# A change to a kernel

A Trainium2 kernel in raw Bass. Each change is traced through the code before it is run; then its result is given, and at the end why.

## The inputs

From the reference program:

~~~python
D_MODEL = 1024
BATCH = 1
SEQ = 512
DEPTH = 1
D_MIX = D_MODEL
ATTN_HEAD_DIM = 64
ATTN_HEADS = (D_MIX // 2) // ATTN_HEAD_DIM
ATTN_KV_HEADS = 2
ATTN_WIDTH = ATTN_HEADS * ATTN_HEAD_DIM
ATTN_KV_WIDTH = ATTN_KV_HEADS * ATTN_HEAD_DIM
WINDOW = 128
BLOCK = 128
ROPE_THETA = 10000.0
GLA_HEADS = 4
GLA_WIDTH = D_MIX - ATTN_WIDTH
GLA_DV = GLA_WIDTH // GLA_HEADS
GLA_DK = GLA_DV // 2
GLA_QK_WIDTH = GLA_HEADS * GLA_DK
GLA_GATE_RANK = 16
GLA_GATE_TAU = 16.0
GLA_CHUNK = 64
D_FF = 2816
PLE_DIM = 256
EPS = 1e-6
IN_SIZES = (ATTN_WIDTH, ATTN_KV_WIDTH, ATTN_KV_WIDTH,
            GLA_QK_WIDTH, GLA_QK_WIDTH, GLA_WIDTH, GLA_GATE_RANK, GLA_WIDTH)
D_IN = sum(IN_SIZES)
DEPTH_2 = 2
CHUNK = 64
Q_BLOCK = 128
ROPE_THETA_2 = 500000.0
ROPE_FRACTION = 4
NORM_EPS = 1e-6
N_MIXERS = 2
DIFF_HEAD_DIM = 64
DIFF_HEADS = D_MODEL // (2 * DIFF_HEAD_DIM)
DIFF_V_DIM = 2 * DIFF_HEAD_DIM
DSA_HEAD_DIM = 64
DSA_HEADS = D_MODEL // DSA_HEAD_DIM
DSA_Q_RANK = D_MODEL // 4
def setup_inputs(seed=0):
    out = dict(first_inputs(seed))
    for name, value in second_inputs(seed + 1).items():
        if name != "x":
            out[name + "_2"] = value
    return out
def setup_inputs(seed=0):
    import zlib
    import numpy as np
    out = dict(_drawn_inputs(seed))
    spreads = {}
    factors = {'q_norm': 7.131,
     'k_norm': 6.378,
     'attn_sinks': 7.237,
     'gla_b_gate': 2.745,
     'ple_gate_norm': 4.716,
     'norm_mix_2': 2.681,
     'norm_mlp_2': 2.733,
     'diff_q_norm_2': 5.074,
     'diff_k_norm_2': 5.011,
     'diff_lam_k1_2': 6.801,
     'diff_subln_2': 4.07,
     'dsa_cq_norm_2': 7.723,
     'dsa_q_norm_2': 8.0,
     'dsa_k_norm_2': 8.0}
    for name, (base, spread) in spreads.items():
        noise = np.random.default_rng([zlib.crc32(name.encode()), seed]).standard_normal(out[name].shape)
        drawn = base * np.exp(spread * noise) if base else spread * noise
        out[name] = __import__('jax').numpy.asarray(drawn.astype(out[name].dtype))
    for name, factor in factors.items():
        out[name] = (out[name] * factor).astype(out[name].dtype)
    return out
~~~

## The kernel

This version passes the check below. Parts that the changes do not touch are left out, as marked.

~~~python
from contextlib import ExitStack
import math
import numpy as np
import concourse.bass as bass
from concourse import mybir
F32 = mybir.dt.float32
F32R = mybir.dt.float32r
BF16 = mybir.dt.bfloat16
I32 = mybir.dt.int32
U8 = mybir.dt.uint8
ALU = mybir.AluOpType
ACT = mybir.ActivationFunctionType
AX = mybir.AxisListType
P = 128
D = 1024
S = 512
KT = D // P
NT = S // P
BC = 256
EPS = 1e-6
BIG = 1e30
HD = 64
F1 = 2816
F2 = 4096
GROUPS1 = [8, 8, 6]
GROUPS2 = [8, 8, 8, 8]
TOPK = 128
LAM_INIT = 0.8 - 0.6 * math.exp(0.0)
# ... lines 29 to 35 stand in the diff
    72, 73, 74, 75, 76, 77, 78, 79, 80, 82, 84, 85, 86)
G_ROWS = 87
NORM_GAIN = [G_FFN1, G_MIX, G_FFN2, G_PLEG, G_MIX0, G_MLP0, G_MIX1, G_MLP1]
def constants():
# ... lines 40 to 65 left out
    first = np.where(kj < P, -BIG, band).astype(np.float32)
# ... lines 67 to 72 left out
    half = np.zeros((P, 2, P), np.float32)
# ... lines 74 to 97 left out
def program(nc, io, out):
# ... lines 99 to 101 left out
    with ctx:
# ... lines 103 to 105 left out
        def sem(name):
            if name not in sems:
                sems[name] = ctx.enter_context(nc.semaphore(name))
            return sems[name]
# ... lines 110 to 125 left out
        xg2_hi, xg2_lo, h2_hi, h2_lo, free_x2, free_h2 = h_hi, h_lo, xg_hi, xg_lo, free_h, free_x
# ... lines 127 to 139 left out
        rs_sq = sb("rs_sq", [P, P])
# ... lines 141 to 148 left out
        gcol = sb("gcol", [P, 8])
        ident = sb("ident", [P, P])
# ... lines 151 to 157 left out
        eps = sb("eps", [P, 1])
        one = sb("one", [P, 1])
        sm = sb("sm", [P, 96])
# ... lines 161 to 166 stand in the diff
        TILES = {"gq": 5, "gla": 4, "dq": 8, "dk": 8, "sua": 4, "sub": 4, "cq": 2, "kx": 1, "sk": 8, "sq": 8}
        def use(name, kind, v=0):
            if name in ("a2", "a3"):
                per = {"_oc": KT, "_hi": 0}.get(kind, KT * NT)
                return sem("pairs" + kind), v + (per if name == "a3" else 0)
            users = {"_hi": ("gla", "sua", "sub", "cq"), "_rot": ("gq",), "_sin": ("gq",), "_cos": ("gq",),
                     "_out": ("gq", "gla", "sua", "sub", "cq")}.get(kind, tuple(TILES))
            each = {"_rms": lambda n: 1, "_rs": lambda n: 1, "_sq": lambda n: (TILES[n] + 1) // 2,
                    "_msq": lambda n: (TILES[n] + 1) // 2}.get(kind, TILES.get)
            return sem("norm" + kind), v + sum(each(n) for n in users[:users.index(name)])
        SHARED = ("sua", "sub")
# ... lines 178 to 186 left out
        def load(e, c, j, src, nk=KT, cols=BC):
            if c >= 2 or not isinstance(j, int):
                e.wait_ge(sem("lo_done"), 2 * j + (c - 1))
            dst = w_raw[:, c % 2, :].rearrange("p (k f) -> p k f", f=BC)[:, 0:nk, 0:cols]
            e.dma_start(dst, src).then_inc(sem(f"landed{c % 2}"), 16)
# ... lines 192 to 195 left out
        def hi(e, c, j=0):
# ... lines 197 to 202 left out
            e.activation(w_hi[:, c % 2, 0:n], w_raw[:, c % 2, 0:n], ACT.Copy).then_inc(sem("hi_done"), 1)
# ... lines 204 to 210 left out
        def hi_part(e, c, q):
# ... lines 212 to 215 left out
            ins = e.activation(w_hi[:, c % 2, cols], w_raw[:, c % 2, cols], ACT.Copy)
            ins.then_inc(sem("hi_done") if q == 3 else sem("hi_part"), 1)
        def lo_part(e, c, q):
# ... lines 219 to 223 left out
            ins = e.tensor_tensor(w_lo[:, c % 2, cols], w_raw[:, c % 2, cols], w_hi[:, c % 2, cols].bitcast(F32),
                                  ALU.subtract)
            if q == 3:
                ins.then_inc(sem("lo_done"), 1)
# ... lines 228 to 260 left out
        p0 = [b[:, :, :] for b in (buf_c, buf_d)]
# ... lines 262 to 291 left out
        widx = sm[:, 32:64].rearrange("p (n h) -> p n h", n=NT)
        no_sinks = sm[:, 88:96]
        top8 = sm[:, 80:88]
        GN = {
            "gq": dict(tiles=[(aq[:, t, :], t, t, gcol[:, 0:1]) for t in range(4)] + [(ak, 4, 4, gains[:, G_KN:G_KN + 1])],
                       pairs=[aq[:, 0:2, :], aq[:, 2:4, :], ak.unsqueeze(1)], sel=0),
            "dq": dict(tiles=[(q2[:, t, :], q2[:, t, :], t, gcol[:, 1:2]) for t in range(KT)], sel=0,
# ... lines 299 to 308 left out
            "sua": dict(tiles=[(q2[:, t, :], t, t, gcol[:, 3:4]) for t in range(4)], sel=1,
                        pairs=[q2[:, 2 * i:2 * i + 2, :] for i in range(2)]),
            "sub": dict(tiles=[(q2[:, 4 + t, :], 4 + t, t, gcol[:, 3:4]) for t in range(4)], sel=1,
                        pairs=[q2[:, 4 + 2 * i:6 + 2 * i, :] for i in range(2)]),
            "cq": dict(tiles=[(cq[:, t, :], t, 0, gains[:, G_CQ + t:G_CQ + t + 1]) for t in range(2)], sel=2, pairs=[cq]),
        }
        def squares(name, i):
            if name == "sq":
# ... lines 317 to 323 stand in the diff
            return bank[6 + i % 2]
        def xg(p):
            return (xg_hi, xg_lo) if p < 4 else (xg2_hi, xg2_lo)
        def hidden(p):
# ... lines 328 to 333 left out
        def _(sp):
# ... lines 335 to 337 left out
            sp.dma_start(ident[:], io["c_ident"]).then_inc(sem("const_a"), 16)
# ... lines 339 to 345 left out
            def row(r, src):
# ... lines 347 to 351 left out
            for g, name in ((G_MIX, "mix_norm"), (G_FFN2, "ffn2_norm"), (G_PLEG, "ple_gate_norm"), (G_PLE, "ple_norm"),
                            (G_GLA, "gla_out_norm"), (G_SUB, "diff_subln_2"), (G_CQ, "dsa_cq_norm_2"), (G_BG, "gla_b_gate")):
                row(g, as_rows(io[name]))
# ... lines 355 to 357 left out
            for g, name in ((G_QN, "q_norm"), (G_KN, "k_norm"), (G_DQ, "diff_q_norm_2"), (G_DK, "diff_k_norm_2"),
                            (G_SQ, "dsa_q_norm_2"), (G_SK, "dsa_k_norm_2")):
                for half in range(2):
                    n_rows += 1
                    sp.dma_start(stack[g:g + 1, HD * half:HD * half + HD], io[name]).then_inc(sem("gain_rows"), 16)
            for g, names in ((G_LQ, ("diff_lam_q1_2", "diff_lam_q2_2")), (G_LK, ("diff_lam_k1_2", "diff_lam_k2_2"))):
                for half in range(2):
                    n_rows += 1
                    sp.dma_start(stack[g:g + 1, HD * half:HD * half + HD], io[names[half]]).then_inc(sem("gain_rows"), 16)
# ... lines 367 to 516 left out
        def _(pe):
            def mm(out, lhsT, rhs, start=True, stop=True):
                return pe.matmul(out, lhsT, rhs, start=start, stop=stop)
# ... lines 520 to 541 left out
            def tok_part(c, m, width, per_bank, after=None, a=(xg_hi, xg_lo), mid=None):
                for t in range(NT):
                    dst = two(c, m + t // per_bank)[:, (t % per_bank) * width:(t % per_bank + 1) * width]
                    ts = slice(t * P, (t + 1) * P)
# ... lines 546 to 592 left out
            def gn_stat(name, i):
                d = GN[name]
                pe.wait_ge(*((sem("q_sq"), i + 1) if name == "sq" else use(name, "_sq", i + 1)))
                if i == 0 and use(name, "_rms")[1]:
# ... lines 597 to 606 stand in the diff
                if i >= 2:
                    pe.wait_ge(*use("gq", "_sin", i - 1))
                mm(bank[4 + i % 2], rot[:], buf_a[:, i % 2, :]).then_inc(use("gq", "_rot")[0], 1)
            def gn_step(name, i, rope=False):
                idx = GN[name]["tiles"][i][2]
                if i == 0:
                    pe.wait_ge(*use(name, "_rs", 1))
                    if name in SHARED:
                        pe.wait_ge(sem("rs_shared"), SHARED.index(name) + 1)
# ... lines 616 to 620 left out
                dst = spread_bank(i)
                mm(dst, spread[:, idx * P:(idx + 1) * P], rs_hi[:]).then_inc(use(name, "_bc")[0], 1)
                if rope and i >= 1:
                    rotate(i - 1)
            def rope_turn(r):
# ... lines 626 to 628 left out
                mm(bank[5], rot[:], buf_a[:, r % 2, :]).then_inc(sem("rope_rot"), 1)
            pe.wait_ge(sem("const_a"), 16)
            pe.wait_ge(sem("gain_ffn1"), 16)
            pe.transpose(bank[7][:, 0:KT], sin_t[0:KT, 0:P], ident[0:KT, 0:KT]).then_inc(sem("gains_t"), 1)
            for n in range(NT):
                pe.wait_ge(sem(f"x_in{n}"), 16)
                for k in range(KT):
                    if (n, k) == (0, KT - 1):
                        pe.wait_ge(sem("gains_c"), 1)
                    last = pe.transpose(bank[k][:, n * P:(n + 1) * P], arena[:, n * D + k * P:n * D + (k + 1) * P], ident[:])
                    if n == NT - 1:
                        last.then_inc(sem("x_tr"), 1)
            def all_gains(g):
# ... lines 642 to 644 left out
                pe.transpose(bank[7][:, 0:G_ROWS], cos_t[0:G_ROWS, 0:P], ident[0:G_ROWS, 0:G_ROWS]).then_inc(sem("gains_t"), 1)
# ... lines 646 to 661 left out
            def setup(g):
# ... lines 663 to 665 left out
                mm(bank[7], mean[0:1, :], arena[0:1, 1024:1536]).then_inc(sem("pos_mm"), 1)
# ... lines 667 to 669 left out
                mm(bank[6][:, 8:16], mean[0:8, :], sm[0:8, 66:74]).then_inc(sem("lam_mm"), 1)
# ... lines 671 to 686 left out
            for m in range(2):
                mm(bank[6 + m], wgu[:, m * P:(m + 1) * P], glr).then_inc(sem("gate_mm"), 1)
# ... lines 689 to 693 left out
            def a1_scores(u):
# ... lines 695 to 697 left out
                for half in range(2):
                    dst = bank[a1_bank(u) + half]
# ... lines 700 to 704 left out
                for b in range(2):
                    n = 2 * (u % 2) + b
                    for half in range(2):
                        hs = slice(HD * half, HD * half + HD)
                        keys = ak if half == kv else ak_swap
                        first = P if n == 0 else 0
# ... lines 711 to 759 left out
            def gla_level(l):
                pe.wait_ge(sem("gla_k"), FORMED.index(l) + 1)
                pe.wait_ge(sem("gla_q"), (2, 4, 5, 7, 8, 9, 10)[FORMED.index(l)])
# ... lines 763 to 819 left out
            def wout(name, p, waits, first=0):
# ... lines 821 to 841 left out
            def embed_down(g):
                if g == 1:
                    pe.wait_ge(sem("emb_ssq"), 7)
                    mm(bank[5], mean[:], emb_sum).then_inc(sem("emb_ms"), 1)
                    pe.wait_ge(sem("pos_f32"), 1)
                    mm(bank[7], mean[0:1, :], pos_row).then_inc(sem("pos_mm"), 1)
# ... lines 848 to 903 left out
            def pairs_attention(name, dsa, early=False):
                units = MASK_UNITS if dsa else PAIR_UNITS
                def score_bank(u, cc):
                    return bank[2 * ((u + 1) % 2) + cc]
                def scores(u):
# ... lines 909 to 924 left out
                    for cc in range(2):
                        dst = score_bank(u, cc)
# ... lines 927 to 931 left out
                def transposes(u):
                    g, n = units[u]
                    pe.wait_ge(*use(name, "_exp" if dsa else "_prob", u + 1))
                    if dsa:
                        if u >= 1:
                            pe.wait_ge(*use(name, "_ptc", u))
                        else:
                            pe.wait_ge(sem("n0_ptc"), 2)
                        for cc in range(2):
                            for J in range(n + 1):
                                last = pe.transpose(bank[4 + cc][:, J * P:(J + 1) * P],
                                                    probs3(u, cc, n)[:, J * P:(J + 1) * P], ident[:])
                    else:
                        if u >= 2:
                            pe.wait_ge(*use(name, "_ptc", u - 1))
                        for J in range(n + 1):
                            last = pe.transpose(bank[4 + u % 2][:, J * P:(J + 1) * P],
                                                free_x2[:, 6 + u % 2, J * P:(J + 1) * P], ident[:])
                    last.then_inc(use(name, "_t")[0], 1)
                def values(u):
                    g, n = units[u]
                    pe.wait_ge(*use(name, "_ptc", u + 1))
                    if dsa and u == 0:
                        pe.wait_ge(sem("n0_oc"), 1)
                    elif dsa and u % NT == 0:
                        pe.wait_ge(sem("a3_raw"), u // NT)
                    elif u % NT == 0 and u >= 2 * NT:
                        pe.wait_ge(*use(name, "_oc", u // NT - 1))
                    for J in range(n + 1):
                        for cc in range(2 if dsa else 1):
                            if dsa:
                                dst = bank[6][HD * cc:HD * cc + HD, u % NT * P:(u % NT + 1) * P]
# ... lines 964 to 970 stand in the diff
                        pe.wait_ge(sem("n0_oc"), 2)
                    else:
                        pe.wait_ge(sem("a3_rows"), q)
                    pe.wait_ge(sem("a3_recip"), q + 1)
                    for i in range(8):
                        cc = i % 2
                        last = mm(bank[7][HD * cc:HD * cc + HD, i // 2 * P:(i // 2 + 1) * P],
                                  recip3[:, q % 2, i:i + 1].to_broadcast([P, HD]), ident[:])
# ... lines 979 to 982 left out
                scores(1)
                if dsa:
                    first_values(1)
# ... lines 986 to 1000 stand in the diff
                    pairs_attention("a2", False, early=True)
            tok_blk(c + 11, mid=lambda t: rope_turn(3) if t == 3 else None, a=xg(4), after=first_pair)
            pe.wait_ge(sem("evac"), c + 12)
# ... lines 1004 to 1012 left out
            gn_stat("sub", 0)
            pe.wait_ge(*use("a2", "_oc", 7))
            gn_step("sua", 0)
            gn_stat("sub", 1)
            gn_step("sua", 1)
            gn_step("sua", 2)
            begin(at["wout2"])
            for k in range(4):
                pe.wait_ge(*use("sua", "_out", k + 1))
                wout2_half(0, (k,))
                if k == 0:
                    gn_step("sua", 3)
            begin(at["wout2"] + 1)
            wout2_half(1, (0, 1))
            gn_step("sub", 0)
            wout2_half(1, (2,))
            gn_step("sub", 1)
            wout2_half(1, (3,))
            gn_step("sub", 2)
            for k in range(4, KT):
                pe.wait_ge(*use("sub", "_out", k - 3))
# ... lines 1034 to 1101 left out
            def first_scores(h):
# ... lines 1103 to 1105 left out
                else:
                    pe.wait_ge(sem("rs_q"), 1)
# ... lines 1108 to 1133 left out
            def in_v(b, i):
# ... lines 1135 to 1144 left out
                if j == 10:
                    pe.wait_ge(*use("sq", "_rms", 1))
                    pe.transpose(bank[4][:, P:2 * P], rs_sq[:], ident[:]).then_inc(sem("rs_t"), 1)
# ... lines 1148 to 1172 left out
            def last_blocks(c, waits):
# ... lines 1174 to 1197 left out
                for t in range(NT):
                    dst = last_bank(c + 3, t)[:, 0:BC]
                    ts = slice(t * P, (t + 1) * P)
# ... lines 1201 to 1216 left out
        def _(act):
            def a(out_, in_, f, **kw):
                return act.activation(out_, in_, f, **kw)
            def fin(p, t):
                a(xg(p)[0][:, t, :], x_res[:, t, :], ACT.Copy, scale=ngain(p, t)).then_inc(sem("xg_hi_done"), 1)
# ... lines 1222 to 1231 left out
            def ffn(name, groups, p, gated, p_next, between=None, before_down=None):
                stats(p)
                for g, tiles in enumerate(groups):
                    c, h0, s0 = at[name, g, "up"], hcount[0], scount[0]
                    hcount[0] += tiles // 2
                    def gated_pair(j, first=False):
# ... lines 1238 to 1244 left out
                        a(hidden(p)[0][:, bass.ds(2 * j, 2), :], buf_d[:], ACT.Copy).then_inc(sem("h_hi_done"), 1)
                        hi(act, c + 3, j)
                    def square_pair(j, first=False):
                        if first:
                            hi(act, c + 2, j)
                        for s_ in range(2):
                            act.wait_ge(sem("hmul"), 2 * j + (h0 + s_ + 1))
                            a(hidden(p)[0][:, bass.ds(4 * j + 2 * s_, 2), :], buf_d[:], ACT.Copy).then_inc(sem("h_hi_done"), 1)
                            if s_ or not first:
                                hi(act, c + 2 + s_, j)
                    pair, n_pairs = (gated_pair, tiles // 2) if gated else (square_pair, tiles // 4)
                    if g == 0:
                        pair(0, first=True)
# ... lines 1258 to 1272 left out
            def sqrt_table():
                a(sm[:, 70:71], eps[:], ACT.Sqrt)
            def gn_square(name, i):
                src = GN[name]["pairs"][i]
                if name not in ("sua", "sub") and use(name, "_msq", i)[1]:
                    act.wait_ge(*use(name, "_msq", i))
                a(squares(name, i)[:, 0:src.shape[1], :], src, ACT.Square).then_inc(use(name, "_sq")[0], 1)
            def gn_rms(name):
# ... lines 1281 to 1287 stand in the diff
                    last = a(rs_hi[0:16, n * P:(n + 1) * P], rs_part[32 * n:32 * n + 16, 0, :], ACT.Copy)
                last.then_inc(sem("rs_shared"), 1)
            def gn_split(name, dst):
                for i, (z, o, idx, g) in enumerate(GN[name]["tiles"]):
                    act.wait_ge(*use(name, "_nrm", i + 1))
                    a(dst[:, o, :], scaled(name, i), ACT.Copy).then_inc(use(name, "_hi")[0], 1)
# ... lines 1294 to 1297 left out
            def setup(g):
# ... lines 1299 to 1301 left out
                a(sm[:, 74:76], bank[6][:, 0:2], ACT.Exp).then_inc(sem("lam_exp"), 1)
                tables(0)
            act.wait_ge(sem("memsets"), 1)
            a(sm[:, 70:71], eps[:], ACT.Copy)
# ... lines 1306 to 1316 left out
            def a1_exp(u):
                so = 16 * (u % 2)
# ... lines 1319 to 1321 left out
                for i in range(4):
                    a(a1_p(u)[:, i // 2, (i % 2) * 256:(i % 2 + 1) * 256],
                      bank[a1_bank(u) + i // 2][:, (i % 2) * 256:(i % 2 + 1) * 256], ACT.Exp,
                      bias=sm[:, so + 4 + i:so + 5 + i], accum_out=sm[:, so + 8 + i:so + 9 + i])
                a(sm[:, so + 12:so + 16], sm[:, so + 12:so + 16], ACT.Exp).then_inc(sem("a1_exp"), 1)
# ... lines 1327 to 1333 left out
            for i in range(9):
# ... lines 1335 to 1338 left out
                if i == 4:
# ... lines 1340 to 1344 left out
                    a(buf_c[:], buf_c[:], ACT.Ln, bias=one[:]).then_inc(sem("gate_ln"), 1)
# ... lines 1346 to 1363 left out
            def a1_ptc(h):
# ... lines 1365 to 1367 left out
                a(free_x[:, 6 + 2 * (h % 2):8 + 2 * (h % 2), :], psum[:, 4:6, :], ACT.Copy).then_inc(sem("a1_ptc"), 1)
            def a1_hi(t):
                act.wait_ge(sem("a1_pv"), 2 * t + 2)
                a(h_hi[:, t, :], bank[6 + t % 2], ACT.Copy).then_inc(sem("a1_hi"), 1)
# ... lines 1372 to 1382 left out
            for hp in range(2):
                act.wait_ge(sem("gla_x"), hp + 1)
                a(cross_of[:, hp, :, 0:4 * P], psum[:, 4 + 2 * hp:6 + 2 * hp, :], ACT.Copy).then_inc(sem("gla_xc"), 1)
            act.wait_ge(sem("gla_x"), 3)
            a(cross_of[:, :, :, 4 * P:6 * P].rearrange("p m h x -> p h m x"),
              psum[:, 2:4, :].rearrange("p h (m x) -> p h m x", m=2), ACT.Copy).then_inc(sem("gla_xc"), 1)
# ... lines 1389 to 1409 left out
            def embed_down(g):
                if g == 0:
                    act.wait_ge(sem("p_tr"), 2)
                    a(p_hi[:], psum[:, 6:8, :], ACT.Copy).then_inc(sem("p_hi"), 1)
                if g == 1:
                    act.wait_ge(sem("emb_ms"), 1)
                    a(emb_rms, bank[5], ACT.Sqrt, bias=eps[:]).then_inc(sem("emb_rms"), 1)
            def embed(g):
                if g == 0:
                    c = at["proj"]
                    act.wait_ge(sem("ssq_done"), 21)
                    for t in range(KT):
# ... lines 1422 to 1429 left out
                        a(emb[:, t, :], emb_bank(t), ACT.Copy).then_inc(done, 1)
# ... lines 1431 to 1452 left out
            def v_last():
                act.wait_ge(sem("pe_blk"), c + 12)
                for t in (2, 3):
                    last = a(v2[:, t, 3 * BC:4 * BC], two(c + 11, 1)[:, (t % 2) * BC:(t % 2 + 1) * BC], ACT.Copy,
                             scale=rstd_tok[:, t:t + 1])
                last.then_inc(sem("v_half"), 1)
# ... lines 1459 to 1465 stand in the diff
                    for cc in range(2):
                        g, n = units[u]
                        row = probs3(u, cc, n) if dsa else free_h2[:, 8 + cc, 0:w] if u == 0 else free_x2[:, 2 * (u % 3) + cc, 0:w]
                        last = a(row, bank[2 * ((u + 1) % 2) + cc][:, 0:w], ACT.Exp,
                                 scale=rs_q[:, n, 2 * g + cc:2 * g + cc + 1] if dsa else 1.0,
                                 bias=sm[:, so + cc:so + cc + 1],
                                 accum_out=sums3[:, u // NT % 2, 2 * (u % NT) + cc:2 * (u % NT) + cc + 1] if dsa else
                                 sm[:, so + 2 + cc:so + 3 + cc])
                    last.then_inc(use(name, "_exp")[0], 1)
# ... lines 1475 to 1486 stand in the diff
                        act.wait_ge(sem("a3_raw"), g + 1)
                        n, g0 = 1 + g // 2, 4 * (g % 2)
                        a(h2_hi[:, g0:g0 + 4, n * P:(n + 1) * P], buf_c[:, g % 2, :].rearrange("p (a q) -> p a q", q=P),
                          ACT.Copy).then_inc(use(name, "_hi")[0], 1)
                    else:
                        act.wait_ge(*use(name, "_pv", 4 * (g + 1)))
                        a(q2[:, g, :], bank[6 + g % 2], ACT.Copy).then_inc(use(name, "_oc")[0], 1)
                        if g == KT - 1:
                            gn_spread_hi("sua")
                        if g % 2:
                            act.wait_ge(*use(name, "_oc", g + 1))
                            gn_square(("sua", "sub")[g // 4], g // 2 % 2)
                exp(0)
                if dsa:
                    v_copies(c + 11, 3 * BC, (2, 3))
                else:
# ... lines 1503 to 1511 stand in the diff
                        act.wait_ge(sem("a3_spread"), u // NT + 1)
                        a(buf_d[:, u // NT % 2, :], bank[7], ACT.Copy).then_inc(sem("a3_rows"), 1)
                    if dsa and u == 0:
# ... lines 1515 to 1521 left out
                if not dsa:
                    gn_rms("sua")
                out_tile(len(units) // NT - 1)
            pairs_attention("a2", False)
            gn_rms("sub")
            gn_split("sua", h2_hi)
            gn_spread_hi("sub")
            gn_split("sub", h2_hi)
# ... lines 1530 to 1540 left out
            def up_copies(b, n, dst, done=0, between=None):
                for t in range(n):
# ... lines 1543 to 1546 left out
                    a(dst[:, t, :], pair_bank(b, t), ACT.Copy).then_inc(sem("up_copied") if t < n - 1 else sem("evac"), 1)
# ... lines 1548 to 1576 left out
            def uq_tile(t):
# ... lines 1578 to 1581 left out
                ins = a(sq_sq[:, t, :], pair_bank(c + 7, t), ACT.Square)
                if t % 2:
                    ins.then_inc(sem("q_sq"), 1)
                ins = a(q2[:, t, :], pair_bank(c + 7, t), ACT.Copy, scale=gcol[:, 2:3])
                ins.then_inc(sem("up_copied") if t < KT - 1 else sem("evac"), 1)
            for t in range(KT):
# ... lines 1588 to 1591 left out
                if t == 3:
                    act.wait_ge(sem(f"landed{(c + 8) % 2}"), 16 * ((c + 8) // 2 + 1))
                    act.wait_ge(sem("pe_blk"), c + 7)
                    a(w_hi[:, (c + 8) % 2, 0:KT * BC // 2], w_raw[:, (c + 8) % 2, 0:KT * BC // 2],
                      ACT.Copy).then_inc(sem("hi_done"), 1)
                if t == 4:
                    gn_rms("sk")
            def first_exp(h):
                act.wait_ge(sem("n0_m"), h + 1)
                for cc in range(2):
                    for g in range(4):
                        i, part = 4 * cc + g, slice(g * P, (g + 1) * P)
                        head = 2 * (4 * h + g) + cc
                        last = a(p0[h][:, cc, part], bank0(h)[:, cc, part], ACT.Exp, scale=rs_q[:, 0, head:head + 1],
                                 bias=sm0[:, 3 * h, i:i + 1], accum_out=sm0[:, 3 * h + 1, i:i + 1])
                last.then_inc(sem("n0_exp"), 1)
            def first_ptc(h):
                act.wait_ge(sem("n0_t"), h + 1)
                a(pt0[h], bank0(h), ACT.Copy).then_inc(sem("n0_ptc"), 1)
            def first_out(h):
                act.wait_ge(sem("n0_pv"), h + 1)
                a(h2_hi[:, 4 * h:4 * h + 4, 0:P], bank[6 + h].rearrange("p (a q) -> p a q", q=P),
                  ACT.Copy).then_inc(sem("n0_hi"), 1)
# ... lines 1615 to 1630 left out
            for i in range(2):
                act.wait_ge(sem("base_tr"), i + 1)
                a(arena[:, 0:4096].rearrange("p (n d) -> p n d", n=NT)[:, 2 * i:2 * i + 2, S + BC:D],
                  bank[4 + i].rearrange("p (n c) -> p n c", c=BC), ACT.Copy).then_inc(sem("y_base"), 1)
            for n in range(NT):
                act.wait_ge(sem("y_tr"), n + 1)
                a(arena[:, n * D:n * D + S], bank[4 + n], ACT.Copy).then_inc(sem("y_half"), 1)
        @block.vector
        def _(dve):
            chain = [0]
            def link(ins):
                chain[0] += 1
                ins.then_inc(sem("dve_chain"), 1)
                dve.wait_ge(sem("dve_chain"), chain[0])
            def tt(o, x, y, op):
                return dve.tensor_tensor(o, x, y, op)
            def stt(o, x, s_, y, op0, op1):
                return dve.scalar_tensor_tensor(out=o, in0=x, scalar=s_, in1=y, op0=op0, op1=op1)
            def ts(o, x, s1, s2, op0, op1=None):
                if op1 is None:
                    return dve.tensor_scalar(o, x, s1, None, op0)
                return dve.tensor_scalar(o, x, s1, s2, op0, op1)
# ... lines 1653 to 1689 left out
            def ffn(name, groups, p, gated, scale, p_next, between=None, before_down=None, in_down=None):
                hid_hi, hid_lo = hidden(p)
                stats(p)
                for g, tiles in enumerate(groups):
                    c, h0, s0 = at[name, g, "up"], hcount[0], scount[0]
                    hcount[0] += tiles // 2
                    def gated_pair(j, first=False):
# ... lines 1697 to 1700 left out
                        dve.wait_ge(sem("silu"), j + (s0 + 1))
# ... lines 1702 to 1706 left out
                    def square_pair(j, first=False):
                        if first:
                            lo(dve, c + 2, j)
                        for s_ in range(2):
                            evac_scaled(c + s_, buf_b, j)
                            dve.wait_ge(sem("evac"), 2 * j + (c + s_ + 1))
                            stt(buf_d[:], buf_b[:], 0.0, buf_b[:], ALU.max, ALU.mult).then_inc(sem("hmul"), 1)
# ... lines 1714 to 1737 left out
            def gn_rsqrt(name):
                dve.wait_ge(*use(name, "_rms", 1))
                link(dve.reciprocal(rs_sq[:], rs_sq[:]))
                ins = dve.tensor_copy(rs_part[:, 0, :], rs_sq[:])
                if name in SHARED:
                    ins.then_inc(sem("rs_rounded"), 1)
                    dve.wait_ge(sem("rs_rounded"), SHARED.index(name) + 1)
# ... lines 1745 to 1752 left out
            def gn_scale(name, i):
                z, o, idx, g = GN[name]["tiles"][i]
                dve.wait_ge(*use(name, "_bc", i + 1))
                o = scaled(name, i) if isinstance(o, int) else o
                if g is None:
                    ins = tt(o, spread_bank(i), z, ALU.mult)
                else:
                    ins = stt(o, spread_bank(i), g, z, ALU.mult, ALU.mult)
                ins.then_inc(use(name, "_nrm")[0], 1)
# ... lines 1762 to 1790 left out
                tiles = GN[name]["tiles"]
# ... lines 1792 to 1803 left out
            def angles(k):
# ... lines 1805 to 1817 left out
                ts(cos_t[:], cos_t[:], -1.0, math.pi / 2, ALU.mult, ALU.add).then_inc(sem("angles"), 1)
            def setup(g):
# ... lines 1820 to 1831 left out
                ts(sm[0:8, 66:74], ident[0:8, 0:8], gains[0:8, G_SINK:G_SINK + 1], None, ALU.mult).then_inc(sem("lam_prod"), 1)
            dve.memset(eps[:], EPS).then_inc(sem("memsets"), 1)
# ... lines 1834 to 1883 left out
            stt(buf_c[:], buf_a[:], -1.0, buf_a[:], ALU.mult, ALU.max).then_inc(sem("gate_abs"), 1)
# ... lines 1885 to 1904 left out
            def gla_keys(l):
                dve.wait_ge(sem("gla_e"), (2, 4, 5, 8, 9, 10, 11)[FORMED.index(l)])
# ... lines 1907 to 1938 left out
            def a1_max(h):
                so = 16 * (h % 2)
# ... lines 1941 to 1947 left out
                tt(sm[:, so + 12:so + 16].rearrange("p (a b) -> p a b", b=2), low, sink, ALU.subtract).then_inc(sem("a1_m"), 1)
            def a1_norm(h):
                so = 16 * (h % 2)
# ... lines 1951 to 1954 left out
                tt(pv, pv, sm[:, so + 8:so + 12].unsqueeze(2).to_broadcast([P, 4, 2 * P]), ALU.mult).then_inc(sem("a1_prob"), 1)
# ... lines 1956 to 1973 left out
            def gla_acc(l):
                pair = PAIR[l]
                dve.wait_ge(sem("gla_s"), 3 + USED.index(l))
                dve.wait_ge(sem("gla_acc"), 2 + USED.index(l))
# ... lines 1978 to 2009 left out
            for h in range(4):
# ... lines 2011 to 2013 left out
                stt(gla_o[:, h, :], bank[4 + h], gains[:, G_GLA:G_GLA + 1], gog[:, h, :], ALU.mult, ALU.mult).then_inc(sem("gla_oc"), 1)
# ... lines 2015 to 2040 left out
            for i in range(4):
# ... lines 2042 to 2044 left out
                link(tt(ei, ei, si, ALU.mult))
                for t in (2 * i, 2 * i + 1):
                    tt(x_res[:, t, :], x_res[:, t, :], emb[:, t, :], ALU.add).then_inc(sem("ple_x"), 1)
# ... lines 2048 to 2061 left out
            for i in range(4):
                evac_scaled(c + 4 + i, k2[:, 2 * i:2 * i + 2, :])
                lo(dve, c + 6 + i)
                for t in (range(4), range(4, 8), (), ())[i]:
                    gn_scale("dq", t)
                if i in (1, 2):
                    rope(i - 1)
            gn_rsqrt("dk")
            for i in range(3):
                evac_tok(c + 8 + i, v2, i * BC)
                lo(dve, c + 10 + i)
                for t in (range(4), range(4, 8), ())[i]:
                    gn_scale("dk", t)
                if i == 1:
                    rope(2)
            def v_last():
                dve.wait_ge(sem("pe_blk"), c + 12)
                for t in (0, 1):
                    last = ts(v2[:, t, 3 * BC:4 * BC], two(c + 11, 0)[:, t * BC:(t + 1) * BC], rstd_tok[:, t:t + 1], None, ALU.mult)
                last.then_inc(sem("evac"), 1)
            def pairs_attention(name, dsa, between=None, early=False):
# ... lines 2083 to 2089 stand in the diff
                        link(ins)
# ... lines 2091 to 2106 stand in the diff
                def divide(q):
                    dve.wait_ge(*use(name, "_pv", NT * q + 4))
                    dve.wait_ge(sem("a3_rows"), q + 1)
                    if q >= 2:
# ... lines 2111 to 2125 left out
                for u, (g, n) in enumerate(units):
# ... lines 2127 to 2130 left out
                    if u + 2 < len(units):
# ... lines 2132 to 2155 left out
            def score_row(n):
                row = index_score[n]
                return (row, row[:, 1, P:2 * P]) if n == 3 else (row[:, 0:(n + 1) * P], row[:, n * P:(n + 1) * P])
            def index_sum(n, between=None):
                w = (n + 1) * P
                sc, last = score_row(n)
                for hh in range(8):
                    u = 8 * (n - 1) + hh
                    dve.wait_ge(sem("dot_relu"), u + 1)
                    if hh == 0:
                        ts(sc, halves(n, buf_c[:, u % 2, 0:w]), widx[:, n, 0:1], None, ALU.mult).then_inc(sem("dot_acc"), 1)
                    else:
                        dve.wait_ge(sem("dot_acc"), u)
                        stt(sc, halves(n, buf_c[:, u % 2, 0:w]), widx[:, n, hh:hh + 1], sc, ALU.mult, ALU.add).then_inc(sem("dot_acc"), 1)
# ... lines 2170 to 2245 left out
            dve.reciprocal(rs_q[:], bank[4][:, P:2 * P].rearrange("p (n r) -> p n r", r=32)[:, :, 0:16]).then_inc(sem("rs_q"), 1)
            take(2, 2)
            def first_max(h):
                dve.wait_ge(sem("n0_s"), h + 1)
                if h == 0:
                    dve.wait_ge(sem("rs_q"), 1)
# ... lines 2252 to 2256 left out
            def first_norm(h):
# ... lines 2258 to 2260 left out
                tt(heads8(p0[h]), heads8(p0[h]), r.unsqueeze(2).to_broadcast([P, 8, P]), ALU.mult).then_inc(sem("n0_prob"), 1)
# ... lines 2262 to 2297 left out
            def y_last(t):
                dve.wait_ge(sem("y_mm"), t + 1)
                tt(y[:, t, S + BC:D], last_bank(NB - 1, t)[:, 0:BC], y[:, t, S + BC:D], ALU.add).then_inc(sem("y_last"), 1)
# ... lines 2301 to 2308 left out
        def _(pool):
            def add_squares(ready, done, r0, d0, dst):
                for t in range(1, KT):
                    pool.wait_ge(sem(ready), r0 + t + 1)
                    if t == 1:
                        ins = pool.tensor_tensor(dst, sq[:, 0, :], sq[:, 1, :], ALU.add)
                    else:
                        pool.wait_ge(sem(done), d0 + t - 1)
                        ins = pool.tensor_tensor(dst, dst, sq[:, t % 2, :], ALU.add)
                    ins.then_inc(sem(done), 1)
# ... lines 2319 to 2391 left out
~~~

## The check

Each version is built for the chip and then run in the instruction-level simulator with its race detector on. The run must end, and the outputs must be finite and agree with the reference within bounds. A version can fail by a data race, a semaphore race, a deadlock, NaN or inf, wrong values, a read of memory that it has not written, or a refusal by the build. The simulator fills memory that was never written with NaN and refuses most reads of bytes that still belong to an earlier tile.

## Change 1, to the kernel above

~~~diff
--- before.py
+++ after.py
@@ -29,7 +29,7 @@
 LEVELS = [64, 32, 16, 8, 4, 2, 1]
 TWO_PI = 2 * math.pi
 ROUND = 1.5 * 2.0 ** 23
-PAIR_UNITS = [(g, n) for g in range(KT) for n in (3, 1, 2, 0)]
+PAIR_UNITS = [(g, n) for g in range(KT) for n in (3, 2, 1, 0)]
 MASK_UNITS = [(g, n) for n in range(1, NT) for g in range(KT)]
 G_FFN1, G_MIX, G_FFN2, G_PLEG, G_PLE, G_MIX0, G_MLP0, G_MIX1, G_MLP1 = range(0, 72, 8)
 G_QN, G_KN, G_GLA, G_DQ, G_DK, G_SUB, G_SQ, G_SK, G_CQ, G_BG, G_LQ, G_LK, G_SINK = (
@@ -161,6 +161,7 @@
         sums3 = sb("sums3", [P, 2, 8])
         recip3 = sb("recip3", [P, 2, 8])
         rs_q = sb("rs_q", [P, NT, 2 * KT])
+        eps_s0 = rs_q[:].rearrange("p a b -> p (a b)").rearrange("p (h j t) -> p h j t", h=2, j=NT)
         sm0 = sb("sm0", [P, 6, 8])
         psum = ctx.enter_context(nc.psum_tensor("psum", [P, 8, S], F32))
         bank = [psum[:, i, :] for i in range(8)]
@@ -317,7 +318,7 @@
                 return GN[name]["pairs"][i]
             return {"sua": (buf_a, buf_b), "sub": (buf_c, sq)}.get(name, (sq,) * 4)[i]
         def stat_rows(name):
-            return bank[5][:, 2 * P:3 * P] if name == "sua" else bank[4][:, 0:P]
+            return bank[5][:, 3 * P:4 * P] if name == "sua" else bank[4][:, 0:P]
         def scaled(name, i):
             return (buf_a, buf_b)[0 if name == "gq" else i // 2 % 2][:, i % 2, :]
         def spread_bank(i):
@@ -597,10 +598,17 @@
                     pe.wait_ge(*use(name, "_rms"))
                 for j in range(d["pairs"][i].shape[1]):
                     idx = d["tiles"][2 * i + j][2]
-                    first, final = 2 * i + j == 0, 2 * i + j == len(d["tiles"]) - 1
+                    undivided = name in ("sua", "sub")
+                    first, final = 2 * i + j == 0, 2 * i + j == len(d["tiles"]) - 1 and not undivided
                     for n in range(NT):
                         last = mm(stat_rows(name)[32 * n:32 * n + 32, :], sel[:, d["sel"], 14 - 2 * idx:46 - 2 * idx],
                                   squares(name, i)[:, j, n * P:(n + 1) * P], first, final)
+                if undivided and i == 1:
+                    half = ("sua", "sub").index(name)
+                    pe.wait_ge(sem("eps_s0"), 4 * half + 4)
+                    for n in range(NT):
+                        last = mm(stat_rows(name)[32 * n:32 * n + 8, :],
+                                  eps_s0[:, half, NT - 1 - n, :], ident[:], False, True)
                 last.then_inc(use(name, "_msq")[0], 1)
             def rotate(i):
                 pe.wait_ge(*use("gq", "_nrm", i + 1))
@@ -964,7 +972,8 @@
                                 v = v2[:, J, (2 * g + cc) * HD:(2 * g + cc + 1) * HD]
                             else:
                                 dst, v = bank[6 + g % 2][:, n * P:(n + 1) * P], v2[:, J, g * P:(g + 1) * P]
-                            last = mm(dst, v, free_x2[:, 8 + 2 * (u % 2) + cc, J * P:(J + 1) * P], J == 0, J == n)
+                            row = 8 + 2 * (u % 2) + cc if dsa else 8 + u % 4
+                            last = mm(dst, v, free_x2[:, row, J * P:(J + 1) * P], J == 0, J == n)
                     last.then_inc(use(name, "_pv")[0], 1)
                 def spread_sums(q):
                     if q == 0:
@@ -986,15 +995,18 @@
                 for u in range(len(units)):
                     if u + 2 < len(units):
                         scores(u + 2)
+                    if not dsa and u == 21:
+                        pe.wait_ge(*use(name, "_ptc", u - 1))
+                        gn_stat("sua", 0)
+                        gn_stat("sua", 1)
                     transposes(u)
                     if dsa and u % NT == 3:
                         spread_sums(u // NT)
-                    if u >= 1:
-                        values(u - 1)
-                    if not dsa and u == 20:
-                        gn_stat("sua", 0)
-                        gn_stat("sua", 1)
-                values(len(units) - 1)
+                    lag = 1 if dsa else 2
+                    if u >= lag:
+                        values(u - lag)
+                for u in range(len(units) - lag, len(units)):
+                    values(u)
             def first_pair(t):
                 if t == 2:
                     pe.wait_ge(sem("evac"), c + 11)
@@ -1281,7 +1293,11 @@
                 act.wait_ge(*use(name, "_msq", len(GN[name]["pairs"])))
                 if use(name, "_rs")[1]:
                     act.wait_ge(*use(name, "_rs"))
-                a(rs_sq[:], stat_rows(name), ACT.Sqrt, bias=eps[:]).then_inc(use(name, "_rms")[0], 1)
+                if name in ("sua", "sub"):
+                    ins = a(rs_sq[:], stat_rows(name), ACT.Sqrt)
+                else:
+                    ins = a(rs_sq[:], stat_rows(name), ACT.Sqrt, bias=eps[:])
+                ins.then_inc(use(name, "_rms")[0], 1)
             def gn_spread_hi(name):
                 act.wait_ge(sem("rs_rounded"), SHARED.index(name) + 1)
                 for n in range(NT):
@@ -1459,7 +1475,7 @@
             def pairs_attention(name, dsa):
                 units = MASK_UNITS if dsa else PAIR_UNITS
                 def exp(u):
-                    w, so = (units[u][1] + 1) * P, 8 * (u % 4)
+                    w, so = (units[u][1] + 1) * P, 8 * (u % (4 if dsa else 8))
                     act.wait_ge(*use(name, "_m", u + 1))
                     if u >= 3:
                         act.wait_ge(*use(name, "_t", u - 2))
@@ -1475,12 +1491,12 @@
                 def ptc(u):
                     w = (units[u][1] + 1) * P
                     act.wait_ge(*use(name, "_t", u + 1))
-                    if u >= 2:
-                        act.wait_ge(*use(name, "_pv", u - 1))
+                    if u >= (2 if dsa else 4):
+                        act.wait_ge(*use(name, "_pv", u - 1 if dsa else u - 3))
                     if dsa:
                         last = a(free_x2[:, 8 + 2 * (u % 2):10 + 2 * (u % 2), 0:w], psum[:, 4:6, 0:w], ACT.Copy)
                     else:
-                        last = a(free_x2[:, 8 + 2 * (u % 2), 0:w], bank[4 + u % 2][:, 0:w], ACT.Copy)
+                        last = a(free_x2[:, 8 + u % 4, 0:w], bank[4 + u % 2][:, 0:w], ACT.Copy)
                     last.then_inc(use(name, "_ptc")[0], 1)
                 def out_tile(g):
                     if dsa:
@@ -1503,9 +1519,12 @@
                     v_last()
                 exp(1)
                 for u, (g, n) in enumerate(units):
-                    ptc(u)
+                    if dsa:
+                        ptc(u)
                     if u + 2 < len(units):
                         exp(u + 2)
+                    if not dsa:
+                        ptc(u)
                     if u % NT == 1 and u > NT:
                         out_tile(u // NT - 1)
                     if dsa and u % NT == 3:
@@ -2083,7 +2102,7 @@
                 units = MASK_UNITS if dsa else PAIR_UNITS
                 def smax(u):
                     g, n = units[u]
-                    w, so, b = (n + 1) * P, 8 * (u % 4), 2 * ((u + 1) % 2)
+                    w, so, b = (n + 1) * P, 8 * (u % (4 if dsa else 8)), 2 * ((u + 1) % 2)
                     dve.wait_ge(*use(name, "_s", u + 1))
                     ins = dve.tensor_reduce(sm[:, so:so + 2], psum[:, b:b + 2, 0:w], AX.X, ALU.max, negate=True)
                     if dsa:
@@ -2091,16 +2110,19 @@
                         ins = tt(sm[:, so:so + 2], sm[:, so:so + 2], rs_q[:, n, 2 * g:2 * g + 2], ALU.mult)
                     ins.then_inc(use(name, "_m")[0], 1)
                 def norm(u):
-                    w, so = (units[u][1] + 1) * P, 8 * (u % 4)
+                    w, so = (units[u][1] + 1) * P, 8 * (u % 8)
                     dve.wait_ge(*use(name, "_exp", u + 1))
-                    link(dve.reciprocal(sm[:, so + 4:so + 6], sm[:, so + 2:so + 4]))
+                    link(dve.reciprocal(sm[:, so + 5:so + 6], sm[:, so + 3:so + 4]))
+                    link(stt(sm[:, so + 4:so + 5], sm[:, so + 2:so + 3], gcol[:, 4:5], sm[:, so + 5:so + 6], ALU.mult, ALU.mult))
                     p0, p1 = (free_x2[:, 2 * (u % 3) + cc, 0:w] if u else free_h2[:, 8 + cc, 0:w] for cc in range(2))
                     d = free_x2[:, 6 + u % 2, 0:w]
-                    ts(p0, p0, sm[:, so + 4:so + 5], None, ALU.mult)
-                    link(tt(sm[:, so + 5:so + 6], sm[:, so + 5:so + 6], gcol[:, 4:5], ALU.mult))
                     if u >= 2:
                         dve.wait_ge(*use(name, "_t", u - 1))
-                    stt(d, p1, sm[:, so + 5:so + 6], p0, ALU.mult, ALU.add).then_inc(use(name, "_prob")[0], 1)
+                    stt(d, p1, sm[:, so + 4:so + 5], p0, ALU.mult, ALU.add).then_inc(use(name, "_prob")[0], 1)
+                    if u % NT == NT - 1:
+                        g = u // NT
+                        s0 = sm[:, 32 * (g % 2):32 * (g % 2) + 32].rearrange("p (j e) -> p j e", e=8)[:, :, 2:3].to_broadcast([P, NT, 2])
+                        stt(eps_s0[:, g // 4, :, 2 * (g % 4):2 * (g % 4) + 2], s0, eps[:], s0, ALU.mult, ALU.mult).then_inc(sem("eps_s0"), 1)
                 def recips(q):
                     dve.wait_ge(*use(name, "_exp", NT * q + 4))
                     dve.reciprocal(recip3[:, q % 2, :], sums3[:, q % 2, :]).then_inc(sem("a3_recip"), 1)
~~~

### Trace

1. The hunks in order.
   - `PAIR_UNITS` order becomes (3, 2, 1, 0).
   - `eps_s0` is a [P, 2, 4, 8] view of `rs_q`.
   - `stat_rows("sua")` moves to bank 5 columns 384:512.
   - `gn_stat` gains a wait on `eps_s0` and four matmuls that add `eps_s0` rows for sua and sub.
   - `values` and `ptc` use `free_x2` row 8 + u % 4 for a2. Values lag by two units, and the sua statistics are issued at u == 21.
   - `gn_rms` drops `bias=eps` for sua and sub.
   - `exp`, `smax` and `norm` use sm slots 8 * (u % 8). ACT issues `exp(u + 2)` before `ptc(u)`.
   - `norm` leaves p0 unscaled, multiplies p1 by s0 * gcol4 / s1, and writes `eps_s0` once per g.

2. Algebra of `norm`. Slot so+5 takes 1/s1 and so+4 takes s0 * gcol4 / s1, so d = p0 + p1 * s0 * gcol4 / s1. That is s0 times the old value. An RMS norm with eps * s0² in place of eps gives the same result, and `stt(..., s0, eps[:], s0, MULT, MULT)` is eps * s0². The reciprocal and the `stt` into so+4 are each closed by `link`. Values hold.

3. Indices of `eps_s0`. For g = 0 the units are u = 0..3 with n = 3, 2, 1, 0 in slots 0, 8, 16, 24, so j = 3 - n. PE reads `NT - 1 - n`, which matches. For g = 5, 32 * (5 % 2) = 32 and u = 20..23 use slots 32..56; the target is half 1, columns 2:4. The statistic window `14 - 2 * idx` puts tile idx on rows 2*idx and 2*idx + 1, so tile 1 uses rows 2 and 3. 2 * 4 * 8 = 64 equals 4 * 16 elements of `rs_q`. Layout holds.

4. Lifetimes. Slots of g are next overwritten at u = 4g + 8 by `smax`, on DVE, after its own `norm(4g + 3)`. Columns 32:64 of sm are also `widx`, whose printed reader is the later `index_sum`; its writer is left out. `rs_q` is rewritten by the reciprocal of bank 4 in the later mixer, and no printed earlier user conflicts. No race shows.

5. Bank 5 for the sua statistics. Transposes of odd u go to bank 5 with n = 2 or 0, so they end at column 384 or 128; columns 384:512 are free of them. Could a transpose clear the accumulation bits mid-group? Both `gn_stat` calls run back to back at u = 21 before `transposes(21)`, so the group is complete by then, and the PSUM page of the Trainium skill says such a clear touches bits, not data. The preceding wait is `_ptc` u - 1 = 20, so ACT has finished unit 19's read of bank 5. No collision from it.

6. Deadlock at u = 21? ACT squares tiles 2 and 3 inside `out_tile(3)` at its u = 17, waiting for `_pv` 16, which is `values(15)`, issued by PE at u = 17. The `eps_s0` wait of 4 is met after `norm(15)`. For sub the wait is 8, met after `norm(31)`. Both are reachable.

7. Row ring. `ptc(4)` writes row 8 after `_pv` 1, which is `values(0)`, issued at PE u = 2. At u = 31, `ptc(31)` needs `_pv` 28, `values(27)`, issued at u = 29. The tail issues values 30 and 31. `exp(u + 2)` before `ptc(u)` needs `_t` u, which is transpose u - 1, and that depends on `ptc(u - 3)` at most. No cycle. The DSA branch keeps its old numbers.

8. Is every input of the new square root positive? `a(rs_sq[:], stat_rows(name), ACT.Sqrt)` reads all 128 partitions. In quadrant n the selection matmuls write 32 rows. The tiles of sua and sub have idx 0..3, so nonzero sums fall on rows 0..7. The eight-tile `dq` use of the same window form needs every column from 0 to 29 but the selected pair to be zero in its plane. For plane 1, its own four tiles already require zeros around the pair. Its definition is left out, but the same pattern gives 0 in rows 8..31.

9. What do the added matmuls cover? Their output is `[32 * n:32 * n + 8, :]`, rows 0..7 only. The old `bias=eps[:]` gave rows 8..31 the value sqrt(1e-6) = 0.001. Now those rows hold sqrt(0) = 0.

10. Who consumes them? `gn_rsqrt` runs `dve.reciprocal(rs_sq[:], rs_sq[:])` over all partitions, so rows 8..31 of each quadrant become 1/0 = inf, where they were 1000. `tensor_copy(rs_part[:, 0, :], rs_sq[:])` keeps them, and `gn_spread_hi` copies `rs_part[32 * n:32 * n + 16, 0, :]` to `rs_hi[0:16, ...]`, so rows 8..15 carry inf.

11. Do zeros in `spread` hide them? `mm(dst, spread[:, idx * P:(idx + 1) * P], rs_hi[:])` contracts over all rows of `rs_hi`. For idx 0 to 3 the weights of rows 8..15 must be 0 for the old values of 1000 not to corrupt the result. 0 * inf is NaN, summed into every column of the spread bank. `gn_scale` multiplies it into z, so `h2_hi` and the second output projection receive NaN.

12. Ranking. The scheduling, ring and bank changes hold. The missing eps on the unused statistic rows is met on every schedule, at the first sua reciprocal. The forecast is inf there and NaN after it; the one reservation is the unprinted padding of selection plane 1.

Verdict before the run: it produces NaN or inf (chance of passing: 7 in 100).

### Result

The version produced NaN or inf.

~~~text
NonfiniteError: rs_sq has 12288 nonfinite elements, 75%
~~~

## Trying a fix

Steps 8 to 10 found this fault. `rs_sq` has 128 × 128 = 16384 elements, and 12288 are 96 partitions of it: rows 8..31 of four quadrants, 75%. A repair can bound them before `dve.reciprocal` while rows 0..7 keep `eps_s0`; `gn_rsqrt` serves both halves.

~~~diff
--- before.py
+++ after.py
@@ -1757,4 +1757,6 @@
             def gn_rsqrt(name):
                 dve.wait_ge(*use(name, "_rms", 1))
+                if name in SHARED:
+                    link(ts(rs_sq[:], rs_sq[:], 1e-4, None, ALU.max))
                 link(dve.reciprocal(rs_sq[:], rs_sq[:]))
                 ins = dve.tensor_copy(rs_part[:, 0, :], rs_sq[:])
~~~

The unused rows become 1e-4 and their reciprocals 10000, finite and multiplied by zero weights. In rows 0..7 s0 is at least about 1, since the maximum is subtracted before `Exp`, so the root is at least about 0.001 and the clamp leaves it alone. `link` orders the clamp before the reciprocal. The remaining risk is a fault hidden until now: the `widx` columns, the reuse of `rs_q`, or left-out uses of row slots. Chance of passing: 80 in 100.

The patched version passed the check.

The run confirms that a floor under `rs_sq` ahead of the reciprocal removes the infinities and leaves the outputs within bounds; the patched version was not run on a chip. The patch cures the fault and gives up no part of the change, at the price of one more DVE instruction for each of sua and sub. A nonzero bias on the idle rows in `gn_rms` would be another place. The zero weights named in the forecast rest on the left-out contents of `spread`, and of the idle rows the copy in `gn_spread_hi` carries only rows 8..15 of each quadrant to that product.

## Why change 1 failed

The deciding rule is that a reciprocal over a whole tile needs a nonzero value in every row whose result is checked for being finite or read later, even if only against a zero weight. The message shows that the run refuses inf in `rs_sq` itself. The zeros come from the code: the added matmuls supply their epsilon on `[32 * n:32 * n + 8, :]`, while `gn_rms` and `gn_rsqrt` process the whole tile. The kernel before the change was protected by `bias=eps[:]` on every row.

A chip would likely be harmed (not run): the spread matmul contracts the idle rows that `gn_spread_hi` carries along, and a zero weight times inf is NaN.

The trace in hindsight. The forecast of the trace was right, and steps 8 to 10 decided it. Step 8 rested on the left-out definition of the selection plane, and the count in the message bears it out. Step 11's NaN in the spread bank rests on the left-out contents of `spread`; the failing run stopped at `rs_sq`, so that consequence was not reached. The closed doubts of steps 4 to 7 on slots, bank 5, waits and the row ring concern lines that stand unchanged in the patched version, which passed.

To carry over. When a bias such as epsilon moves from a full-tile instruction into a matmul, compare the rows that the matmul writes with all the rows that the following square root and reciprocal process, idle rows included.
